# Re-timing of the AdaLN modulation dot products across attention and the output projection in `mla()`, with matching changes to pool placement and x prefetch

A Trainium2 kernel in Tile, reviewed for correctness before it was run.

## The reference

~~~python
import math
import jax, jax.numpy as jnp
from jax import lax
import numpy as np
D_MODEL = 1024
BATCH = 1
SEQ = 512
DEPTH = 2
GRID_W = 64
CTX_LEN = 256
N_MIXERS = 2
N_MLA_LAYERS = (DEPTH + N_MIXERS - 1) // N_MIXERS
N_POOL_LAYERS = DEPTH // N_MIXERS
MLA_HEADS = 8
QK_NOPE_DIM = 128
QK_ROPE_DIM = 64
V_HEAD_DIM = 128
Q_LORA_RANK = 384
KV_LORA_RANK = 256
MLA_IN_DIM = Q_LORA_RANK + KV_LORA_RANK + QK_ROPE_DIM
ROPE_THETA = 10000.0
Q_BLOCK = 128
POOL_WINDOWS = (2, 4, 8, 16)
N_POOL_GROUPS = 4
POOL_GROUP_DIM = D_MODEL // N_POOL_GROUPS
PEER_HEADS = 8
PEER_N_KEYS = 128
PEER_N_EXPERTS = PEER_N_KEYS * PEER_N_KEYS
PEER_QUERY_DIM = 256
PEER_HALF = PEER_QUERY_DIM // 2
PEER_TOPK = 16
PEER_BLOCK = 128
LN_EPS = 1e-5
RMS_EPS = 1e-6
DEEPNORM_ALPHA = (2.0 * DEPTH) ** 0.25
DEEPNORM_BETA = (8.0 * DEPTH) ** -0.25
N_MOD = 6
kernel_name = "hybrid_mla_pool_peer_prefix_dit"
def _layernorm(x, g, b):
    xf = x.astype(jnp.float32)
    mu = jnp.mean(xf, axis=-1, keepdims=True)
    var = jnp.mean(jnp.square(xf - mu), axis=-1, keepdims=True)
    return ((xf - mu) * lax.rsqrt(var + LN_EPS) * g + b).astype(x.dtype)
def _rmsnorm(x, g):
    xf = x.astype(jnp.float32)
    return (xf * lax.rsqrt(jnp.mean(jnp.square(xf), axis=-1, keepdims=True) + RMS_EPS) * g).astype(x.dtype)
def _axial_rope_tables(n_tokens):
    rows_n = n_tokens // GRID_W
    row = jnp.repeat(jnp.arange(rows_n), GRID_W).astype(jnp.float32)
    col = jnp.tile(jnp.arange(GRID_W), rows_n).astype(jnp.float32)
    n_freq = QK_ROPE_DIM // 4
    freqs = ROPE_THETA ** (-jnp.arange(n_freq, dtype=jnp.float32) / n_freq)
    ang = jnp.concatenate([row[:, None] * freqs, col[:, None] * freqs], axis=-1)
    return jnp.cos(ang), jnp.sin(ang)
def _apply_rope(x, cos, sin):
    half = x.shape[-1] // 2
    xf = x.astype(jnp.float32)
    x1, x2 = xf[..., :half], xf[..., half:]
    return jnp.concatenate([x1 * cos - x2 * sin, x1 * sin + x2 * cos], axis=-1).astype(x.dtype)
def _block_attention(q, k, v):
    b, s, h, dk = q.shape
    scale = dk ** -0.5
    qb = q.reshape(b, s // Q_BLOCK, Q_BLOCK, h, dk).transpose(1, 0, 2, 3, 4)
    def one(qblk):
        sc = jnp.einsum('bqhd,bkhd->bhqk', qblk, k, preferred_element_type=jnp.float32) * scale
        p = jax.nn.softmax(sc, axis=-1).astype(v.dtype)
        return jnp.einsum('bhqk,bkhd->bqhd', p, v)
    o = lax.map(one, qb)
    return o.transpose(1, 0, 2, 3, 4).reshape(b, s, h * v.shape[-1])
def _mla_qkv(h, rope, w_in, q_norm_g, kv_norm_g, w_uq, w_ukv, with_queries):
    b, l, _ = h.shape
    z = h @ w_in
    c_q = z[..., :Q_LORA_RANK]
    c_kv = z[..., Q_LORA_RANK:Q_LORA_RANK + KV_LORA_RANK]
    k_rope = z[..., Q_LORA_RANK + KV_LORA_RANK:]
    kv = (_rmsnorm(c_kv, kv_norm_g) @ w_ukv).reshape(b, l, MLA_HEADS, QK_NOPE_DIM + V_HEAD_DIM)
    k_nope, v = kv[..., :QK_NOPE_DIM], kv[..., QK_NOPE_DIM:]
    if rope is not None:
        cos, sin = rope
        k_rope = _apply_rope(k_rope, cos, sin)
    k = jnp.concatenate([k_nope, jnp.broadcast_to(k_rope[:, :, None, :], (b, l, MLA_HEADS, QK_ROPE_DIM))], axis=-1)
    if not with_queries:
        return None, k, v
    q = (_rmsnorm(c_q, q_norm_g) @ w_uq).reshape(b, l, MLA_HEADS, QK_NOPE_DIM + QK_ROPE_DIM)
    q_nope, q_rope = q[..., :QK_NOPE_DIM], q[..., QK_NOPE_DIM:]
    if rope is not None:
        q_rope = _apply_rope(q_rope, cos[:, None, :], sin[:, None, :])
    return jnp.concatenate([q_nope, q_rope], axis=-1), k, v
def _centred_mean_minus_self(x, window):
    b, l, ch = x.shape
    xf = x.astype(jnp.float32)
    cs = jnp.concatenate([jnp.zeros((b, 1, ch), jnp.float32), jnp.cumsum(xf, axis=1)], axis=1)
    t = jnp.arange(l)
    lo = jnp.clip(t - window // 2, 0, l)
    hi = jnp.clip(t + window // 2, 0, l)
    tot = jnp.take(cs, hi, axis=1) - jnp.take(cs, lo, axis=1)
    cnt = (hi - lo).astype(jnp.float32)[None, :, None]
    return (tot / cnt - xf).astype(x.dtype)
def _pool_mixer(h, w_in, w_grp, scale, w_out):
    b, l, _ = h.shape
    zg = (h @ w_in).reshape(b, l, N_POOL_GROUPS, POOL_GROUP_DIM)
    pooled = jnp.stack([_centred_mean_minus_self(zg[:, :, g], POOL_WINDOWS[g]) for g in range(N_POOL_GROUPS)], axis=2)
    y = jnp.einsum('blgc,gcd->blgd', pooled, w_grp).reshape(b, l, D_MODEL) * scale
    return y @ w_out
def _peer(h, w_q, k1, k2, u_tab, v_tab):
    b, l, d = h.shape
    q = (h @ w_q).reshape(b, l, PEER_HEADS, 2, PEER_HALF)
    s1 = jnp.einsum('blhc,hnc->blhn', q[..., 0, :], k1, preferred_element_type=jnp.float32)
    s2 = jnp.einsum('blhc,hnc->blhn', q[..., 1, :], k2, preferred_element_type=jnp.float32)
    v1, i1 = lax.top_k(s1, PEER_TOPK)
    v2, i2 = lax.top_k(s2, PEER_TOPK)
    cand_s = (v1[..., :, None] + v2[..., None, :]).reshape(b, l, PEER_HEADS, PEER_TOPK * PEER_TOPK)
    cand_i = (i1[..., :, None] * PEER_N_KEYS + i2[..., None, :]).reshape(b, l, PEER_HEADS, PEER_TOPK * PEER_TOPK)
    top_s, pos = lax.top_k(cand_s, PEER_TOPK)
    idx = jnp.take_along_axis(cand_i, pos, axis=-1)
    g = jax.nn.softmax(top_s, axis=-1).astype(h.dtype)
    n_blk = (b * l) // PEER_BLOCK
    n_sel = PEER_HEADS * PEER_TOPK
    hb = h.reshape(n_blk, PEER_BLOCK, d)
    ib = idx.reshape(n_blk, PEER_BLOCK, n_sel)
    gb = g.reshape(n_blk, PEER_BLOCK, n_sel)
    def one(args):
        hx, ix, gx = args
        u = jnp.take(u_tab, ix, axis=0)
        a = jax.nn.gelu(jnp.einsum('ted,td->te', u, hx), approximate=False)
        vv = jnp.take(v_tab, ix, axis=0)
        return jnp.einsum('te,ted->td', gx * a, vv)
    return lax.map(one, (hb, ib, gb)).reshape(b, l, d)
def _post_norm(x, y, gate, g, b):
    return _layernorm(DEEPNORM_ALPHA * x + gate * y, g, b)
def setup_inputs(seed: int = 0) -> dict:
    key = jax.random.key(seed)
    ks = jax.random.split(key, 24)
    nrm = lambda k, shp, s: jax.random.normal(k, shp, jnp.float32) * s
    D = D_MODEL
    return {
        "x": nrm(ks[0], (BATCH, SEQ, D), 1.0),
        "c": nrm(ks[1], (BATCH, D), 1.0),
        "ctx": nrm(ks[2], (BATCH, CTX_LEN, D), 1.0),
        "c_ctx": nrm(ks[3], (D,), 1.0),
        "w_mod": nrm(ks[4], (DEPTH, D, N_MOD * D), 0.5 * D ** -0.5),
        "b_mod": nrm(ks[5], (DEPTH, N_MOD * D), 0.02),
        "ln_g": 1.0 + nrm(ks[6], (DEPTH, 2, D), 0.05),
        "ln_b": nrm(ks[7], (DEPTH, 2, D), 0.02),
        "mla_w_in": nrm(ks[8], (N_MLA_LAYERS, D, MLA_IN_DIM), D ** -0.5),
        "mla_q_norm": 1.0 + nrm(ks[9], (N_MLA_LAYERS, Q_LORA_RANK), 0.05),
        "mla_kv_norm": 1.0 + nrm(ks[10], (N_MLA_LAYERS, KV_LORA_RANK), 0.05),
        "mla_w_uq": nrm(ks[11], (N_MLA_LAYERS, Q_LORA_RANK, MLA_HEADS * (QK_NOPE_DIM + QK_ROPE_DIM)), Q_LORA_RANK ** -0.5),
        "mla_w_ukv": nrm(ks[12], (N_MLA_LAYERS, KV_LORA_RANK, MLA_HEADS * (QK_NOPE_DIM + V_HEAD_DIM)), KV_LORA_RANK ** -0.5),
        "mla_w_o": nrm(ks[13], (N_MLA_LAYERS, MLA_HEADS * V_HEAD_DIM, D), DEEPNORM_BETA * (MLA_HEADS * V_HEAD_DIM) ** -0.5),
        "pool_w_in": nrm(ks[14], (N_POOL_LAYERS, D, D), D ** -0.5),
        "pool_w_grp": nrm(ks[15], (N_POOL_LAYERS, N_POOL_GROUPS, POOL_GROUP_DIM, POOL_GROUP_DIM), POOL_GROUP_DIM ** -0.5),
        "pool_scale": 1.0 + nrm(ks[16], (N_POOL_LAYERS, D), 0.1),
        "pool_w_out": nrm(ks[17], (N_POOL_LAYERS, D, D), DEEPNORM_BETA * D ** -0.5),
        "peer_w_q": nrm(ks[18], (DEPTH, D, PEER_HEADS * PEER_QUERY_DIM), D ** -0.5),
        "peer_k1": nrm(ks[19], (DEPTH, PEER_HEADS, PEER_N_KEYS, PEER_HALF), PEER_HALF ** -0.5),
        "peer_k2": nrm(ks[20], (DEPTH, PEER_HEADS, PEER_N_KEYS, PEER_HALF), PEER_HALF ** -0.5),
        "peer_u": nrm(ks[21], (DEPTH, PEER_N_EXPERTS, D), D ** -0.5),
        "peer_v": nrm(ks[22], (DEPTH, PEER_N_EXPERTS, D), DEEPNORM_BETA),
    }
def reference(x, c, ctx, c_ctx, w_mod, b_mod, ln_g, ln_b, mla_w_in, mla_q_norm, mla_kv_norm, mla_w_uq, mla_w_ukv, mla_w_o,
              pool_w_in, pool_w_grp, pool_scale, pool_w_out, peer_w_q, peer_k1, peer_k2, peer_u, peer_v):
    b, s, _ = x.shape
    rope = _axial_rope_tables(s)
    silu_c = jax.nn.silu(c)
    silu_ctx = jax.nn.silu(c_ctx)
    for i in range(DEPTH):
        mixer = i % N_MIXERS
        j = i // N_MIXERS
        ctx_needed = any(k % N_MIXERS == 0 for k in range(i + 1, DEPTH))
        ml = (silu_c @ w_mod[i] + b_mod[i])[:, None, :]
        mc = silu_ctx @ w_mod[i] + b_mod[i]
        sh1, sc1, g1, sh2, sc2, g2 = jnp.split(ml, N_MOD, axis=-1)
        csh1, csc1, cg1, csh2, csc2, cg2 = jnp.split(mc, N_MOD, axis=-1)
        hx = x * (1.0 + sc1) + sh1
        hc = ctx * (1.0 + csc1) + csh1
        if mixer == 0:
            w = (mla_w_in[j], mla_q_norm[j], mla_kv_norm[j], mla_w_uq[j], mla_w_ukv[j])
            q, k, v = _mla_qkv(hx, rope, *w, True)
            qc, kc, vc = _mla_qkv(hc, None, *w, ctx_needed)
            y = _block_attention(q, jnp.concatenate([k, kc], axis=1), jnp.concatenate([v, vc], axis=1)) @ mla_w_o[j]
            if ctx_needed:
                yc = _block_attention(qc, kc, vc) @ mla_w_o[j]
        else:
            w = (pool_w_in[j], pool_w_grp[j], pool_scale[j], pool_w_out[j])
            y = _pool_mixer(hx, *w)
            if ctx_needed:
                yc = _pool_mixer(hc, *w)
        pw = (peer_w_q[i], peer_k1[i], peer_k2[i], peer_u[i], peer_v[i])
        x = _post_norm(x, y, g1, ln_g[i, 0], ln_b[i, 0])
        x = _post_norm(x, _peer(x * (1.0 + sc2) + sh2, *pw), g2, ln_g[i, 1], ln_b[i, 1])
        if ctx_needed:
            ctx = _post_norm(ctx, yc, cg1, ln_g[i, 0], ln_b[i, 0])
            ctx = _post_norm(ctx, _peer(ctx * (1.0 + csc2) + csh2, *pw), cg2, ln_g[i, 1], ln_b[i, 1])
    return x
_drawn_inputs = setup_inputs
def setup_inputs(seed=0):
    import zlib
    import numpy as np
    out = dict(_drawn_inputs(seed))
    spreads = {}
    factors = {'ctx': 8.0,
     'c_ctx': 4.011,
     'b_mod': 3.244,
     'mla_q_norm': 8.0,
     'mla_kv_norm': 8.0,
     'mla_w_uq': 4.507,
     'pool_scale': 5.064}
    for name, (base, spread) in spreads.items():
        noise = np.random.default_rng([zlib.crc32(name.encode()), seed]).standard_normal(out[name].shape)
        drawn = base * np.exp(spread * noise) if base else spread * noise
        out[name] = __import__('jax').numpy.asarray(drawn.astype(out[name].dtype))
    for name, factor in factors.items():
        out[name] = (out[name] * factor).astype(out[name].dtype)
    return out
~~~

## The kernel before

This version read memory that it had not written, or went out of bounds:

~~~text
RuntimeError: Attempt to read data for sbuf tensor mcol1_79 (id: 10) accessed memory that's partially uninitialized
~~~

Parts that the change does not touch are left out, as marked.

~~~python
import math
from contextlib import ExitStack
import numpy as np
import concourse.bass as bass
import concourse.tile as tile
from concourse import mybir
from concourse._compat import with_exitstack
from concourse.masks import make_identity
F32 = mybir.dt.float32
BF = mybir.dt.bfloat16
F16 = mybir.dt.float16
I32 = mybir.dt.int32
U32 = mybir.dt.uint32
R32 = mybir.dt.float32r
AF = mybir.ActivationFunctionType
OP = mybir.AluOpType
AX = mybir.AxisListType
PS = bass.MemoryType.PSUM
D = 1024
S = 512
C = 256
L = S + C
NT = S // 128
H = 8
DC = D // 128
QR, KR, RD = 384, 256, 64
DK = 192
NEXP = 16384
TK = 16
NSEL = H * TK
ALPHA = 4.0 ** 0.25
NC_ = 80
ND = 3
TD = ND * 128
GT = 16
GS = 32768.0
CUT = (0, 36, 82, 128)
CMAX = 46
NS = 58
WINDOWS = (2, 4, 8, 16)
# ... lines 41 to 43 left out
def body(ctx: ExitStack, tc, A):
    nc = tc.nc
    ctx.enter_context(tc.manual_schedule())
    const = ctx.enter_context(tc.tile_pool(name="const", bufs=1))
    small = ctx.enter_context(tc.tile_pool(name="small", bufs=4))
    x_mid = [tc.dram_tile([128, NT, D], F32, name=f"x_mid{l}") for l in range(2)]
    x_out = tc.dram_tile([128, NT, D], F32, name="x_out")
    ident = const.tile([128, 128], F32, name="ident")
    make_identity(nc, ident)
    eps = const.tile([128, 3], F32, name="eps")
    nc.vector.memset(eps[:, 0:1], 1e-5)
    nc.vector.memset(eps[:, 1:2], 1e-6)
    rep = const.tile([128, 128, GT], F16, name="rep")
    nc.gpsimd.iota(rep, pattern=[[1, 128], [0, GT]], base=0, channel_multiplier=0,
                   allow_small_or_imprecise_dtypes=True)
    mcol = [const.tile([128, 6, DC], F32, name=f"mcol{l}") for l in range(2)]
    mctx = const.tile([128, 2, DC], F32, name="mctx")
    lncol = const.tile([128, 2, 2, 2, DC], F32, name="lncol")
    nc.gpsimd.dma_start(lncol, A["lncol"])
    coef = const.tile([128, 3, 2, DC], F32, name="coef")
    class Pool:
        def __init__(self, name, side=None, **kw):
            self.cm = tc.tile_pool(name=name, bufs=1, **({"side": side} if side else {}), **kw)
            self.p = self.cm.__enter__()
        def tile(self, *a, **kw):
            return self.p.tile(*a, **kw)
# ... lines 70 to 73 left out
    def mm3(out, a, b, first, last):
        nc.tensor.matmul(out, a[0], b[0], start=first, stop=False)
        nc.tensor.matmul(out, a[0], b[1], start=False, stop=False)
        nc.tensor.matmul(out, a[1], b[0], start=False, stop=last)
    def split(hi, lo, src):
        nc.scalar.copy(hi, src)
        nc.vector.tensor_tensor(lo, src, hi.bitcast(F32), op=OP.subtract)
    def row_form(psum, dst, col):
        for half in range(2):
            p = psum.tile([128, 512], F32, name="tr")
# ... lines 84 to 87 left out
    def load_ln(ln, l, s):
        nc.sync.dma_start(ln[:, 0, :], bcast(A["ln_g"][l, s], D))
        nc.sync.dma_start(ln[:, 1, :], bcast(A["ln_b"][l, s], D))
    def fold(i, l, s, ml, v):
        nc.vector.tensor_tensor(coef[:, i, 0, :], lncol[:, l, s, 0, :], mcol[ml][:, v + 1, :], op=OP.mult)
        nc.vector.tensor_tensor(coef[:, i, 1, :], lncol[:, l, s, 1, :], mcol[ml][:, v + 1, :], op=OP.mult)
        nc.vector.tensor_tensor(coef[:, i, 1, :], coef[:, i, 1, :], mcol[ml][:, v, :], op=OP.add)
    def norm_begin(wk, y, gate):
        r = wk.tile([128, D], F32, name="nr", bufs=3)
        nc.vector.tensor_tensor(r, y, gate, op=OP.mult)
        return r
    def norm_end(wk, x, r):
        nc.vector.scalar_tensor_tensor(r, x, ALPHA, r, op0=OP.mult, op1=OP.add)
        st = small.tile([128, 2, 6], F32, name="st")
        for k in range(2):
            nc.vector.bn_stats(st[:, k, :], r[:, k * 512:(k + 1) * 512])
        mv = small.tile([128, 4], F32, name="mv")
# ... lines 105 to 110 left out
    def affine(wk, xn, ln, dst, engines):
        o = wk.tile([128, D], F32, name="xo", bufs=1)
        engines[0].tensor_tensor(o, xn, ln[:, 0, :], op=OP.mult)
        engines[1].tensor_tensor(o, o, ln[:, 1, :], op=OP.add)
        nc.gpsimd.dma_start(dst, o)
    def to_hT(psum, dst, xn, i):
        for half in range(2):
            p = psum.tile([128, 512], F32, name="tr")
# ... lines 119 to 121 left out
            for k in range(4):
                c = half * 4 + k
                src = p[:, k * 128:(k + 1) * 128]
                if half:
                    nc.vector.tensor_scalar(dst[:, c, :], src, coef[:, i, 0, c:c + 1], coef[:, i, 1, c:c + 1],
                                            op0=OP.mult, op1=OP.add)
                else:
                    nc.scalar.activation(dst[:, c, :], src, AF.Identity, scale=coef[:, i, 0, c:c + 1],
                                         bias=coef[:, i, 1, c:c + 1])
    WQ = 3
    class Route:
        def __init__(self, l, side):
            self.l, self.side = l, side
            self.keep = Pool("keep", side=side)
            self.ids = self.keep.tile([128, 2, NT, H, TK], F32, name="ids")
            self.T = self.keep.tile([128, NT, H, TK], F32, name="T")
            self.pool = Pool("route", side=side)
            self.hT = self.pool.tile([128, DC, S], F32, name="h2T")
            self.kT = self.pool.tile([128, 2 * H, 128], F32, name="kT")
            self.wq = {}
        def fetch(self):
            for hh in range(WQ):
                self.load(hh)
            nc.sync.dma_start(self.kT, A["peer_k"][self.l])
        def begin(self, p):
            self.q = {}
# ... lines 148 to 155 left out
        def q_copy(self, hh, p):
            self.q[hh] = self.pool.tile([128, S], F32, name="qT", bufs=2)
            nc.scalar.copy(self.q[hh], p)
            self.load(hh + WQ)
        def load(self, hh):
            if hh < 2 * H:
                self.wq[hh] = self.pool.tile([128, DC, 128], F32, name="wq", bufs=WQ)
                nc.sync.dma_start(self.wq[hh], A["peer_w_q"][self.l, hh])
    def mla():
        scale = DK ** -0.5
        m1 = Pool("m1")
        sc_c = m1.tile([128, D], F32, name="sc_c")
        sc_x = m1.tile([128, D], F32, name="sc_x")
        bm = m1.tile([128, 2, 6, DC], F32, name="bm")
        def mod_load(l, v, ch):
            w = m1.tile([128, D], F32, name="wmod", bufs=4)
            nc.sync.dma_start(w, A["w_mod"][l, v, ch])
            return w
        def dot(w, s, dst, keep=False):
            o = w
            if keep:
                o = m1.tile([128, D], F32, name="mscr")
            nc.vector.scalar_tensor_tensor(o, w, 1.0, s, op0=OP.mult, op1=OP.mult, accum_out=dst)
        qg = m1.tile([128, 3], F32, name="qg")
        kg = m1.tile([128, 2], F32, name="kg")
        rope = m1.tile([128, 2, NT, 32], F32, name="rope")
        m2 = Pool("m2")
        cqT = [m2.tile([128, 3, S], R32, name=f"cqT{k}") for k in range(2)]
        ckvT = [m2.tile([128, 2, L], R32, name=f"ckvT{k}") for k in range(2)]
        krH = m2.tile([128, L], R32, name="krH")
        krS = m2.tile([128, L], R32, name="krS")
        qrH = m2.tile([128, H, S], R32, name="qrH")
        qrL = m2.tile([128, 4, S], R32, name="qrL")
        vt = m2.tile([128, L // 128, D], F32, name="vt")
        ps = Pool("psZ", space=PS)
        def bank(side=False):
            return ps.tile([128, 512], F32, name="c" if side else "b", bufs=2 if side else 6)
        wv = Pool("mv")
        vw = vt[:, 4:6, :]
        rw = vt[:, 2:4, :].rearrange("p a b -> p (a b)")[:, :3 * 512].rearrange("p (a b) -> p a b", a=3)
        vwh = [wv.tile([128, 2, D], R32, name=f"vw{k}") for k in range(2)]
        rwh = [wv.tile([128, 3, 512], R32, name=f"rw{k}") for k in range(2)]
        ss = wv.tile([128, 2, L // 128], F32, name="ss")
        mv = wv.tile([128, L // 128, 2], F32, name="zmv")
        zst = [wv.tile([128, 2, 6], F32, name=f"zst{k}") for k in range(2)]
        junk = wv.tile([128, QR], F32, name="junq")
        nc.vector.memset(ss[:, 0, :], 1.0)
        zside = [wv.tile([128, 640], F32, name=f"zn{k}") for k in range(2)]
        kside = [wv.tile([128, 2, RD], F32, name=f"kr{k}") for k in range(2)]
        zp = Pool("z")
        zA = [bank() for _ in range(NT)]
        zB = [bank() for _ in range(NT // 2)]
        zC = [bank(True) for _ in range(2)]
        ld = {}
        def z_load(c):
            if c >= DC:
                return
            w0, w1 = first if c == 0 else (mod_load(0, 0, c), mod_load(0, 1, c))
            h_ = zp.tile([128, L], F32, name="hz", bufs=3)
            nc.sync.dma_start(h_[:, :S], A["xT"][:, c, :])
            wi = zp.tile([128, 704], F32, name="wi", bufs=4)
            nc.sync.dma_start(wi, A["mla_w_in"][c * 128:(c + 1) * 128, :])
            if c == 0:
                nc.sync.dma_start(sc_x, bcast(A["c_ctx"], D))
            nc.sync.dma_start(h_[:, S:], A["ctxT"][:, c, :])
            ld[c] = (w0, w1, h_, wi)
        nc.sync.dma_start(sc_c, bcast(A["c"], D))
        first = [mod_load(0, v, 0) for v in range(2)]
        nc.sync.dma_start(bm, A["b_mod"])
        nc.scalar.activation(sc_c, sc_c, AF.Silu)
        z_load(0)
        nc.sync.dma_start(qg, A["mla_q_norm"])
        nc.sync.dma_start(kg, A["mla_kv_norm"])
        nc.sync.dma_start(rope, A["rope"])
        z_load(1)
        for c in range(DC):
            w0, w1, h_, wi = ld.pop(c)
            for v, w in ((0, w0), (1, w1)):
                dot(w, sc_c, mcol[0][:, v, c:c + 1], keep=True)
            if c:
                for v, w in ((0, w0), (1, w1)):
                    dot(w, sc_x, mctx[:, v, c:c + 1])
            z_load(c + 2)
            if c == 2:
                nc.sync.dma_start(vw, A["w_v"])
                nc.sync.dma_start(rw, A["w_qr"])
            if c in (4, 5):
                split(vwh[0][:, c - 4], vwh[1][:, c - 4], vw[:, c - 4])
            if c == 6:
                split(rwh[0], rwh[1], rw)
            if c == 0:
                for v in (1, 4):
                    nc.vector.tensor_scalar(bm[:, :, v, :], bm[:, :, v, :], 1.0, None, op0=OP.add)
            nc.vector.tensor_tensor(mcol[0][:, 0:2, c], mcol[0][:, 0:2, c], bm[:, 0, 0:2, c], op=OP.add)
            nc.scalar.activation(h_[:, :S], h_[:, :S], AF.Identity, scale=mcol[0][:, 1, c:c + 1],
                                 bias=mcol[0][:, 0, c:c + 1])
            if c == 0:
                nc.scalar.activation(sc_x, sc_x, AF.Silu)
                for v, w in ((0, w0), (1, w1)):
                    dot(w, sc_x, mctx[:, v, c:c + 1])
            nc.vector.tensor_tensor(mctx[:, :, c], mctx[:, :, c], bm[:, 0, 0:2, c], op=OP.add)
            nc.scalar.activation(h_[:, S:], h_[:, S:], AF.Identity, scale=mctx[:, 1, c:c + 1],
                                 bias=mctx[:, 0, c:c + 1])
# ... lines 259 to 272 left out
        nc.scalar.activation(eps[:, 2:3], eps[:, 1:2], AF.Sqrt)
        wp = Pool("mw")
        zs, krs = {}, {}
        def rotate(dst, src, t, heads):
# ... lines 277 to 279 left out
            tmp = wp.tile([128, 4, H, 32], F32, name="rtmp", bufs=2)
# ... lines 281 to 285 left out
            nc.vector.tensor_tensor(dst[:, :, :32], t1, t2, op=OP.subtract)
            nc.vector.tensor_tensor(dst[:, :, 32:], t3, t4, op=OP.add)
        parts = {}
        order = (4, 5, 0, 1, 2, 3)
        def turn(dst, col, tiles, src, gain):
# ... lines 291 to 294 left out
            if gain is None:
                w = slice(col, col + n)
                nc.scalar.copy(krH[:, w], p[:, :n])
                nc.scalar.copy(krS[:64, w], p[:64, :n])
                nc.vector.tensor_tensor(krS[64:, w], p[64:, :n], krH[64:, w].bitcast(F32), op=OP.subtract)
            else:
                nc.scalar.activation(dst[0][:, col:col + n], p[:, :n], AF.Copy, scale=gain)
                nc.vector.scalar_tensor_tensor(dst[1][:, col:col + n], p[:, :n], gain,
                                               dst[0][:, col:col + n].bitcast(F32), op0=OP.mult, op1=OP.subtract)
        hraw, hw, qk = {}, {}, {}
        def head_load(h):
            if h < H:
                w = m2.tile([128, 5, 128], F32, name="hw", bufs=2)
                nc.sync.dma_start(w, A["w_head"][h])
                hraw[h] = w
        def head_split(h):
            if h < H:
                hw[h] = [m2.tile([128, 5, 128], R32, name=f"hw{k}") for k in range(2)]
                split(hw[h][0], hw[h][1], hraw.pop(h))
                head_load(h + 2)
        def project(h, part, p):
            w = hw[h]
            if part == 0:
                qk[h] = ([m2.tile([128, S], R32, name=f"qn{k}", bufs=2) for k in range(2)],
                         [m2.tile([128, L], R32, name=f"kn{k}", bufs=2) for k in range(2)])
                for k in range(3):
                    mm3(p, [w[0][:, k], w[1][:, k]], [cqT[0][:, k], cqT[1][:, k]], k == 0, k == 2)
                split(qk[h][0][0], qk[h][0][1], p)
            else:
                c = slice(0, 512) if part == 1 else slice(512, L)
                n = c.stop - c.start
                for k in range(2):
                    mm3(p[:, :n], [w[0][:, 3 + k], w[1][:, 3 + k]], [ckvT[0][:, k, c], ckvT[1][:, k, c]],
                        k == 0, k == 1)
                split(qk[h][1][0][:, c], qk[h][1][1][:, c], p[:, :n])
        head_load(0)
        head_load(1)
        units = [(0, v, ch) for v in (2, 3, 4, 5) for ch in range(DC)] + \
                [(1, v, ch) for v in range(6) for ch in range(DC)]
        queue = []
        def unit_load():
            if units:
                u = units.pop(0)
                queue.append((u, mod_load(*u)))
        def unit():
            if queue:
                (l, v, ch), w = queue.pop(0)
                dot(w, sc_c, mcol[l][:, v, ch:ch + 1])
                unit_load()
        for _ in range(3):
            unit_load()
        def v_tile(t, n=1, side=False):
            for half in range(2):
                p = bank(side)
                for k in range(2):
                    a = [x[:, k, t * 128:(t + 1) * 128] for x in ckvT]
# ... lines 351 to 354 left out
        for tiles in ((4, 5), (0, 1, 2, 3)):
            for t in tiles:
                if t < NT:
                    b = zB[t // 2][:, t % 2 * 256:t % 2 * 256 + 192]
                    parts[t] = [zA[t][:, QR:512], b[:, :128], b[:, 128:]]
                else:
                    b = zC[t - NT]
                    parts[t] = [b[:, :128], b[:, 128:256], b[:, 256:320]]
# ... lines 363 to 369 left out
            if tiles[0] == 0:
                v_tile(4, 0, True)
            w = slice(tiles[0], tiles[-1] + 1)
            nc.vector.tensor_tensor(ss[:, 1, w], mv[:, w, 0], mv[:, w, 0], op=OP.mult)
            nc.vector.tensor_tensor(ss[:, 1, w], ss[:, 1, w], mv[:, w, 1], op=OP.add)
            nc.scalar.activation(ss[:, 0:2, w], ss[:, 0:2, w], AF.Sqrt, bias=eps[:, 1:2])
            nc.vector.reciprocal(ss[:, 0:2, w], ss[:, 0:2, w])
            for t in tiles:
                z = zs[t] = wp.tile([128, 640], F32, name="zn", bufs=4) if t < NT else zside[t - NT]
# ... lines 379 to 385 left out
            for t in tiles:
                kr = krs[t] = wp.tile([128, 2, RD], F32, name="kr", bufs=4) if t < NT else kside[t - NT]
                if t < NT:
                    rotate(kr[:, 0:1, :], parts[t][2][:, None, :], t, 1)
                else:
                    nc.scalar.copy(kr[:, 0, :], parts[t][2])
                nc.scalar.copy(kr[:, 1, :], kr[:, 0, :])
            col = S if tiles[0] >= NT else 0
            for k in range(2):
                turn([ckvT[0][:, k], ckvT[1][:, k]], col, tiles,
# ... lines 396 to 403 left out
        def q_rope(t):
# ... lines 405 to 407 left out
            qr = qrs[t] = wp.tile([128, H, 2, RD], F32, name="qr", bufs=2)
            rotate(qr[:, :, 0, :], p.rearrange("p (h e) -> p h e", h=H), t, H)
            nc.scalar.copy(qr[:, :, 1, :], qr[:, :, 0, :])
        def q_turn(t):
            qr = qrs.pop(t)
            ts = slice(t * 128, (t + 1) * 128)
            for part in range(2):
                p = bank()
# ... lines 416 to 420 left out
                nc.scalar.copy(q, p)
                for r, w in ((0, slice(0, 64)), (1, slice(64, 128))):
                    nc.vector.tensor_tensor(qrL[w, 2 * part:2 * part + 2, ts], p[w, r::2, :],
                                            q[w, r::2, :].bitcast(F32), op=OP.subtract)
# ... lines 425 to 449 left out
        ps.close()
        mO = Pool("mO", side="right")
        wo = {}
        def wo_load(h):
            if h < H:
                wo[h] = mO.tile([128, D], F32, name="wo", bufs=4)
                nc.sync.dma_start(wo[h], A["mla_w_o"][h * 128:(h + 1) * 128, :])
        O = mO.tile([128, NT, D], F32, name="O")
        at = Pool("att")
        pa = Pool("psT", space=PS)
        steps = [(h, t) for h in range(H) for t in range(NT)]
        Sx, Px, PTx, sums = {}, {}, {}, {}
        def scores(i):
            h, t = steps[i]
            tok = slice(t * 128, (t + 1) * 128)
            q, k = qk[h]
            r0 = 64 * (h % 2)
            p = pa.tile([128, 1024], F32, name="s", bufs=2)
            for n0, n1 in ((0, 512), (512, L)):
                mm3(p[:, n0:n1], [x[:, tok] for x in q], [x[:, n0:n1] for x in k], True, False)
                mm(p[:, n0:n1], qrH[:, h, tok], krS[:, n0:n1], False, False)
                mm(p[:, n0:n1], qrL[r0:r0 + 64, h // 2, tok], krH[r0:r0 + 64, n0:n1], False, True)
            mx = sums[i] = small.tile([128, 4], F32, name="mx", bufs=6)
            nc.vector.reduce_max(mx[:, 0:1], p[:, :L], axis=AX.X)
            nc.vector.tensor_scalar(mx[:, 1:2], mx[:, 0:1], -scale, None, op0=OP.mult)
            Sx[i] = p
        def soft(i):
            p, mx = Sx.pop(i), sums[i]
            P = Px[i] = at.tile([128, L], F32, name="P", bufs=3)
            nc.scalar.activation(P, p[:, :L], AF.Exp, scale=scale, bias=mx[:, 1:2], accum_out=mx[:, 2:3])
        def turn_p(i):
            P = Px.pop(i)
            pt = pa.tile([128, 1024], F32, name="pt")
            for k in range(L // 128):
                nc.tensor.transpose(pt[:, k * 128:(k + 1) * 128], P[:, k * 128:(k + 1) * 128], ident)
            PT = PTx[i] = at.tile([128, L // 128, 128], F32, name="PT", bufs=2)
            nc.scalar.copy(PT.rearrange("p a b -> p (a b)"), pt[:, :L])
        def weigh(i):
            h, t = steps[i]
            PT, mx = PTx.pop(i), sums.pop(i)
            po = pa.tile([128, 512], F32, name="po")[:, :128]
            for k in range(L // 128):
# ... lines 492 to 494 left out
        def projection(j):
            h, part = divmod(j + 1, 4)
            if part < 3 and h + 1 < H:
                project(h + 1, part, pa.tile([128, 512], F32, name="qk"))
# ... lines 499 to 503 left out
        for i, (h, t) in enumerate(steps):
            turn_p(i)
            if i + 2 < len(steps):
                scores(i + 2)
            projection(i)
            weigh(i)
            if i + 2 < len(steps):
                soft(i + 2)
            if t == 2:
                head_split(h + 2)
            if 6 <= i < 10:
                wo_load(i - 6)
            want = 6 + min(56, (i + 1) * 56 // 30)
            while done < want:
                unit()
                done += 1
        while False:
            unit()
        for l in range(2):
            v = slice(2, 6) if l == 0 else slice(0, 6)
            nc.vector.tensor_tensor(mcol[l][:, v, :], mcol[l][:, v, :], bm[:, l, v, :], op=OP.add)
        fold(0, 0, 0, 0, 3)
        fold(1, 0, 1, 1, 0)
        fold(2, 1, 0, 1, 3)
        pa.close()
        at.close()
        m2.close()
        m1.close()
        rt = Route(0, "left")
        wk = Pool("mn", side="right")
        pw = Pool("psW", space=PS)
        grow = wk.tile([128, D], F32, name="grow")
        ln = wk.tile([128, 2, D], F32, name="ln")
        load_ln(ln, 0, 0)
        xr = {}
        for t in range(NT):
            xr[t] = wk.tile([128, D], F32, name="xr", bufs=3)
            nc.sync.dma_start(xr[t], A["x"][t * 128:(t + 1) * 128, :])
            if t == 2:
                break
        class PT_:
            def tile(self, shape, dt, name):
                return pw.tile(shape, dt, name="tr", bufs=4)
        tr = PT_()
        OT = {}
        def o_turn(t):
            OT[t] = [wk.tile([128, H, 128], R32, name=f"OT{k}", bufs=2) for k in range(2)]
            for half in range(2):
                p = tr.tile([128, 512], F32, name="tr")
# ... lines 553 to 557 left out
        woh = [[wk.tile([128, D], R32, name=f"wo{k}{h}") for k in range(2)] for h in range(H)]
        def y_tile(t):
            y = pw.tile([128, 1024], F32, name="y", bufs=2)
            for h in range(H):
                if t == 0:
                    split(woh[h][0], woh[h][1], wo.pop(h))
                    wo_load(h + 4)
                for half in range(2):
                    w = slice(half * 512, (half + 1) * 512)
                    mm3(y[:, w], [x[:, h, :] for x in OT[t]], [x[:, w] for x in woh[h]], h == 0, h == H - 1)
            return y
        def y_norm(t, y):
            r = norm_begin(wk, y, grow)
            xn[t] = norm_end(wk, xr[t], r)
            affine(wk, xn[t], ln, x_mid[0][:, t, :], (nc.gpsimd, nc.gpsimd))
        o_turn(0)
        for t in range(NT):
            if t + 1 < NT:
                o_turn(t + 1)
            if t == 0:
                row_form(tr, grow, mcol[0][:, 2, :])
            y = y_tile(t)
            if t == 0:
                rt.fetch()
            if t == 1:
                xr[3] = wk.tile([128, D], F32, name="xr", bufs=3)
                nc.sync.dma_start(xr[3], A["x"][3 * 128:, :])
            if t:
                to_hT(tr, rt.hT[:, :, (t - 1) * 128:t * 128], xn[t - 1], 0)
            y_norm(t, y)
        start = rt.begin(pw.tile([128, 1024], F32, name="y", bufs=2))
        next(start)
        to_hT(tr, rt.hT[:, :, 3 * 128:], xn[3], 0)
        next(start)
        pw.close()
        wk.close()
        mO.close()
        return rt
    def pool_mixer(fin):
        dG, pu, rows_at = fin.dG, fin.psU, fin.rows_at
        win = [rows_at(c, 1)[:, 0, :] for c in range(DC)]
        hf = {3: fin.hf}
        z = fin.flat[:, :NT * D].rearrange("p (t d) -> p t d", t=NT)
        band = fin.flat[:, NT * D:NT * D + 4 * 3 * 144].rearrange("p (g v n) -> p g v n", g=4, v=3)
        nc.sync.dma_start(band, A["band"])
        fin.rest()
        pw = Pool("psP", space=PS)
        class TR:
            def tile(self, shape, dt, name):
                return pw.tile(shape, dt, name="tr", bufs=2)
        tr = TR()
        zp = Pool("pmZ", side="right")
        wh, hq = {}, {}
        def halves(src, name, bufs):
            x = [zp.tile([128, D], R32, name=f"{name}{k}", bufs=bufs) for k in range(2)]
            split(x[0], x[1], src)
            return x
        def z_tile(t, hook):
            if t == 3:
                ps = [pu.tile([128, 512], F32, name=n) for n in ("pA", "pG")]
            else:
                p = pw.tile([128, 1024], F32, name="y", bufs=2)
                ps = [p[:, :512], p[:, 512:]]
            h_ = hf.pop(t)
            hh = hq.pop(t, None)
            for c in range(DC):
                if c == (5 if t == 3 else 3):
                    hook()
                k = c - 1 if t == 3 and c < 5 else c if t != 3 else -1
                if k >= 0 and k not in wh:
                    wh[k] = halves(win[k], f"w{k}", 1)
                for half in range(2):
                    w = slice(half * 512, (half + 1) * 512)
                    if t == 3:
                        mm(ps[half], h_[:, c, :], win[c][:, w], c == 0, c == DC - 1)
                    else:
                        mm3(ps[half], [x[:, c * 128:(c + 1) * 128] for x in hh], [x[:, w] for x in wh[c]],
                            c == 0, c == DC - 1)
# ... lines 636 to 638 left out
        for i, t in enumerate(order):
            if i + 1 < NT:
                xn = fin.tile(order[i + 1])
# ... lines 642 to 648 left out
        fin.close()
        mX = Pool("pmX", side="left")
        yT = [mX.tile([128, DC, S], R32, name=f"yT{k}") for k in range(2)]
        wout = [mX.tile([128, DC, D], R32, name=f"wout{k}") for k in range(2)]
        wg = rows_at(12, 2).rearrange("p a (b n) -> p (a b) n", n=256)
        nc.sync.dma_start(wg, A["pool_w_grp"].rearrange("g (c p) n -> p (g c) n", p=128))
        pT = rows_at(8, 4).rearrange("p a (b n) -> p (a b) n", n=S)
        psc = mX.tile([128, DC], F32, name="psc")
        nc.sync.dma_start(psc, A["pool_scale"])
        raw = win
        for c in range(DC):
            nc.sync.dma_start(raw[c], A["pool_w_out"][c * 128:(c + 1) * 128, :])
        for c in range(DC):
            p = tr.tile([128, 512], F32, name="tr")
            for t in range(NT):
                lo, hi = max(0, t * 128 - 8), min(S, t * 128 + 136)
                nc.tensor.matmul(p[:, lo:hi], z[:, t, c * 128:(c + 1) * 128],
                                 band[:, c // 2, (t > 0) + (t == NT - 1), lo - (t * 128 - 8):hi - (t * 128 - 8)],
                                 start=t == 0, stop=t == NT - 1, skip_group_check=True)
            nc.scalar.copy(pT[:, c, :], p)
        for c in range(DC):
            g, k = divmod(c, 2)
            p = tr.tile([128, 512], F32, name="tr")
# ... lines 672 to 677 left out
        dG.close()
        rt = Route(1, "right")
        rt.fetch()
        wk = Pool("pn", side="left")
        grow = wk.tile([128, D], F32, name="grow")
        ln = wk.tile([128, 2, D], F32, name="ln")
        load_ln(ln, 1, 0)
        xr = {}
        def x_load(t):
            if t < NT:
                xr[t] = wk.tile([128, D], F32, name="xr", bufs=2)
                nc.sync.dma_start(xr[t], x_out[:, t, :])
        x_load(0)
        x_load(1)
        row_form(tr, grow, mcol[1][:, 2, :])
        xn = {}
        for t in range(NT):
            y = pw.tile([128, 1024], F32, name="y", bufs=2)
            for half in range(2):
                w = slice(half * 512, (half + 1) * 512)
                for c in range(DC):
                    mm3(y[:, w], [x[:, c, t * 128:(t + 1) * 128] for x in yT], [x[:, c, w] for x in wout],
# ... lines 700 to 702 left out
            r = norm_begin(wk, y, grow)
            xn[t] = norm_end(wk, xr[t], r)
            x_load(t + 2)
            affine(wk, xn[t], ln, x_mid[1][:, t, :], (nc.gpsimd, nc.gpsimd))
        start = rt.begin(pw.tile([128, 1024], F32, name="y", bufs=2))
# ... lines 708 to 715 left out
    def spread_rows(count, pre, lead, end):
        spec = []
        for b in range(end):
            u = pre + 2 <= b + lead < 128
            g = count[b]
            spec.append((3.88 + 3.88 * u + 1.25 * g, 2.15 + 1.2 * u + 2.9 * g, 1.48 + 1.48 * u))
        u = 0.5
        while True:
            x = [max(0.0, min((u * p - n) / 1.18, (0.9 * p - d) / 1.47)) for p, n, d in spec]
            if sum(x) >= 2 * NSEL:
                break
            u += 0.005
        goal, t = [], 0.0
        for v in x:
            t += v
            goal.append(min(2 * NSEL, int(t)))
        goal[-1] = 2 * NSEL
        return goal + [2 * NSEL] * (128 - end)
# ... lines 734 to 744 left out
    def peer(rt):
        l, X = rt.l, rt.side
        Y = "right" if X == "left" else "left"
        dG = Pool("gates", side=Y)
        ring = dG.tile([128, NS, TD], F32, name="ring")
        flat = ring.rearrange("p a b -> p (a b)")
        pp = Pool("peer", side=Y)
        d1 = Pool("dense1", side=Y)
        hH = pp.tile([128, DC, TD], R32, name="hH")
        hL = pp.tile([128, DC, TD], R32, name="hL")
        h2g = pp.tile([128, D], F32, name="h2g", tag="ga")
        I1T = pp.tile([128, TD], F16, name="I1T")
        I2T = pp.tile([128, TD], F16, name="I2T")
        gT = pp.tile([128, 2, TD], F16, name="gT")
        idx = pp.tile([128, NSEL], I32, name="idx")
        ga = pp.tile([128, NSEL], F32, name="ga_")
        wa = pp.tile([128, NSEL], F32, name="wa")
        psU = Pool("psU", space=PS)
        psA = Pool("psA", space=PS)
        hT, kT, wqs = rt.hT, rt.kT, rt.wq
        ids, T = rt.ids, rt.T
        qp = Pool("routeB", side=X)
        NB = 128
        PRE = NS - CUT[1]
        LEAD = 3
        GEND = 120
# ... lines 771 to 779 left out
        def fetch(n):
            while st["fetch"] < min(n, len(seq)):
                kind, b, k = seq[st["fetch"]]
                r = d1.tile([128, 512], F32, name="raw", bufs=6)
                src = A["peer_uT"] if kind == "U" else A["peer_v"]
                nc.sync.dma_start(r, src[l, b, :, k * 512:(k + 1) * 512])
                raw[st["fetch"]] = r
                st["fetch"] += 1
        def prep(n):
            while st["prep"] < min(n, len(seq)):
                i = st["prep"]
                r = raw.pop(i)
                h_ = d1.tile([128, 512], R32, name="hi", bufs=5)
                l_ = d1.tile([128, 512], R32, name="lo", bufs=5)
# ... lines 794 to 798 left out
        def u_block(b, hook=None):
            p = psU.tile([128, 512], F32, name="pG" if b < PRE + 2 and b % 2 else "pA")
            for k in range(2):
                i = pos_of["U", b, k]
                fetch(i + 6)
                prep(i + 4)
                h_, l_ = HL.pop(i)
                for c in range(4):
                    cc, w = 4 * k + c, slice(c * 128, (c + 1) * 128)
                    mm3(p[:, :TD], (h_[:, w], l_[:, w]), (hH[:, cc, :], hL[:, cc, :]), cc == 0, cc == DC - 1)
                if k == 0 and hook:
# ... lines 810 to 812 left out
            else:
                gel[b] = d2.tile([128, TD], F32, name="gel", bufs=2)
# ... lines 815 to 824 left out
        def score(hh, qT, between=None):
            p = psA.tile([128, 512], F32, name="mm", bufs=4)
# ... lines 827 to 833 left out
            I[hh] = qp.tile([128, NT, TK], U32, name="I", bufs=2)
            top16([(V[hh][:, t, :], I[hh][:, t, :], s_[:, t, :]) for t in range(NT)])
            Ib[hh] = qp.tile([128, NT, TK], BF, name="Ib", bufs=4)
            nc.scalar.copy(Ib[hh], I[hh])
        def pairs(h):
            V1, V2 = V.pop(2 * h), V.pop(2 * h + 1)
            cand = part(1280 + h % 2 * 320, (NT, NC_))
            nc.vector.tensor_tensor(cand[:, :, 0:16], V1[:, :, 0:1].to_broadcast([128, NT, 16]), V2, op=OP.add)
            nc.vector.tensor_tensor(cand[:, :, 16:72].rearrange("p h (a b) -> p h a b", b=8),
                                    V1[:, :, 1:8, None].to_broadcast([128, NT, 7, 8]),
                                    V2[:, :, None, 0:8].to_broadcast([128, NT, 7, 8]), op=OP.add)
            nc.vector.tensor_tensor(cand[:, :, 72:80], V1[:, :, 8:16], V2[:, :, 0:1].to_broadcast([128, NT, 8]),
                                    op=OP.add)
            P = qp.tile([128, NT, TK], U32, name="P", bufs=2)
            top16([(T[:, t, h, :], P[:, t, :], cand[:, t, :]) for t in range(NT)])
            pu = qp.tile([128, NT, TK], U32, name="pu")
# ... lines 850 to 862 left out
            ab = qp.tile([128, 2, NT, TK], BF, name="ab", bufs=2)
# ... lines 864 to 882 left out
        def gather_rows(half):
            p = psA.tile([128, 512], F32, name="mm", bufs=4)
# ... lines 885 to 889 left out
        for hh in range(2 * H):
            if hh not in rt.q:
                p = psA.tile([128, 512], F32, name="mm", bufs=4)
# ... lines 893 to 931 left out
        sm = qp.tile([128, NT, H], F32, name="sm")
# ... lines 933 to 938 left out
        def route(t):
# ... lines 940 to 942 left out
            if t < ND:
                ts = slice(t * 128, (t + 1) * 128)
                p = psA.tile([128, 512], F32, name="mm", bufs=4)
# ... lines 946 to 965 left out
        acc = [psAcc.tile([128, 2, 512], F32, name=f"acc{t}") for t in range(ND)]
        def w_mul(b):
            Wt[b] = d2.tile([128, TD], F32, name="W", bufs=2)
            nc.vector.tensor_tensor(Wt[b], gel.pop(b), ring[:, b % NS, :], op=OP.mult)
        def w_hi(b):
            wh = d2.tile([128, TD], R32, name="WH", bufs=3)
            nc.scalar.copy(wh, Wt[b])
            WHL[b] = [wh]
        def w_lo(b):
            wl = d2.tile([128, TD], R32, name="WL", bufs=3)
# ... lines 976 to 1000 left out
        NG = TD // GT
        oh = {}
        def g_oh(c, g):
            ts, n = slice(g * GT, (g + 1) * GT), CUT[c + 1] - CUT[c]
            o1 = d2.tile([128, 128, GT], F16, name="oh1", bufs=2)
            nc.vector.tensor_tensor(o1, I1T[:, None, ts].to_broadcast([128, 128, GT]), rep, op=OP.is_equal)
            eq = d2.tile([128, CMAX, GT], F16, name="eq2", bufs=1)[:, :n]
            nc.vector.tensor_tensor(eq, I2T[:, None, ts].to_broadcast([128, n, GT]), rep[:, CUT[c]:CUT[c + 1], :],
                                    op=OP.is_equal)
            o2 = d2.tile([128, 2, CMAX, GT], F16, name="oh2", bufs=2)[:, :, :n]
# ... lines 1011 to 1013 left out
        def g_mm(c, g, half):
# ... lines 1015 to 1019 left out
            else:
                p = psU.tile([128, 512], F32, name="pG")
# ... lines 1022 to 1057 left out
        aa = gpp.tile([128, NSEL], F32, name="aa")
        accg = []
        rows, step = {}, {"i": 0, "f": 0}
        def g_fetch(n):
            while step["f"] < min(n, 2 * NSEL):
                i = step["f"]
                r = gpp.tile([128, D], F32, name="row", bufs=4)
# ... lines 1065 to 1069 left out
        def g_step():
# ... lines 1071 to 1073 left out
            if i < NSEL:
                nc.vector.scalar_tensor_tensor(r, r, 1.0, h2g, op0=OP.mult, op1=OP.mult,
                                               accum_out=aa[:, i:i + 1])
                if i == NSEL - 1:
                    nc.scalar.activation(wa, aa, AF.Gelu)
                    nc.vector.tensor_tensor(wa, wa, ga, op=OP.mult)
                    accg.append(pp.tile([128, D], F32, name="accg", tag="ga"))
# ... lines 1081 to 1088 left out
        class Fin:
# ... lines 1090 to 1100 left out
            def tile(self, *a, **kw):
                if len(a) > 1:
                    return psU.tile([128, 512], F32, name="pG")
# ... lines 1104 to 1118 left out
            def finish(self):
                v = {}
                def begin(t):
                    r = self.r[t] = self.wk.tile([128, D], F32, name="nr", bufs=3)
                    v[t] = small.tile([128, 6], F32, name="fv")
# ... lines 1124 to 1148 left out
                root = small.tile([128, 1], F32, name="root")
# ... lines 1150 to 1234 left out
def _constants():
    n_freq = RD // 4
    row = np.repeat(np.arange(S // 64), 64).astype(np.float32)
    col = np.tile(np.arange(64), S // 64).astype(np.float32)
# ... lines 1239 to 1254 left out
def kernel(**inputs):
# ... lines 1256 to 1294 left out
    A = {n: nc.dram_tensor(f"in_{n}_dram", a.shape, mybir.dt.from_np(a.dtype), kind="ExternalInput").ap()
         for n, a in arrays.items()}
    A["peer_v"] = A["peer_v_rows"].rearrange("(l b p) d -> l b p d", l=2, b=128)
    A["out"] = nc.dram_tensor("out_0_dram", (S, D), F32, kind="ExternalOutput").ap()
# ... lines 1299 to 1303 left out
~~~

## The change

Apart from layer 0's v 0 and 1, the modulation vectors of both layers come from 64 streamed dot products before and during attention, plus 16 more for layer 1's last two vectors. Those 16 move into the output-projection loop, where their weight tiles reuse the four `wo` slots once the output weights have been split. `sc_c` and `bm` move to a right-side pool `ml` that outlives `m1`, because the late dot products still read `sc_c` and the bias add after them reads `bm`. The residual-row prefetch drops from three buffers to two to pay for that space, and `fold(2, ...)` moves behind the late dot products.

~~~diff
--- before.py
+++ after.py
@@ -163,11 +163,12 @@
                 nc.sync.dma_start(self.wq[hh], A["peer_w_q"][self.l, hh])
     def mla():
         scale = DK ** -0.5
         m1 = Pool("m1")
-        sc_c = m1.tile([128, D], F32, name="sc_c")
+        ml = Pool("ml", side="right")
+        sc_c = ml.tile([128, D], F32, name="sc_c")
         sc_x = m1.tile([128, D], F32, name="sc_x")
-        bm = m1.tile([128, 2, 6, DC], F32, name="bm")
+        bm = ml.tile([128, 2, 6, DC], F32, name="bm")
         def mod_load(l, v, ch):
             w = m1.tile([128, D], F32, name="wmod", bufs=4)
             nc.sync.dma_start(w, A["w_mod"][l, v, ch])
             return w
@@ -329,14 +330,28 @@
                 split(qk[h][1][0][:, c], qk[h][1][1][:, c], p[:, :n])
         head_load(0)
         head_load(1)
         units = [(0, v, ch) for v in (2, 3, 4, 5) for ch in range(DC)] + \
-                [(1, v, ch) for v in range(6) for ch in range(DC)]
+                [(1, v, ch) for v in range(4) for ch in range(DC)]
         queue = []
         def unit_load():
             if units:
                 u = units.pop(0)
                 queue.append((u, mod_load(*u)))
+        late = [(v, ch) for v in (4, 5) for ch in range(DC)]
+        lateq = []
+        def late_load():
+            if late:
+                v, ch = late.pop(0)
+                w = mO.tile([128, D], F32, name="wo", bufs=4)
+                nc.sync.dma_start(w, A["w_mod"][1, v, ch])
+                lateq.append((v, ch, w))
+        def late_unit(n):
+            for _ in range(n):
+                if lateq:
+                    v, ch, w = lateq.pop(0)
+                    dot(w, sc_c, mcol[1][:, v, ch:ch + 1])
+                    late_load()
         def unit():
             if queue:
                 (l, v, ch), w = queue.pop(0)
                 dot(w, sc_c, mcol[l][:, v, ch:ch + 1])
@@ -512,20 +527,19 @@
             if t == 2:
                 head_split(h + 2)
             if 6 <= i < 10:
                 wo_load(i - 6)
-            want = 6 + min(56, (i + 1) * 56 // 30)
+            want = 6 + min(58, (i + 1) * 58 // 30)
             while done < want:
                 unit()
                 done += 1
-        while False:
+        while queue:
             unit()
         for l in range(2):
-            v = slice(2, 6) if l == 0 else slice(0, 6)
+            v = slice(2, 6) if l == 0 else slice(0, 4)
             nc.vector.tensor_tensor(mcol[l][:, v, :], mcol[l][:, v, :], bm[:, l, v, :], op=OP.add)
         fold(0, 0, 0, 0, 3)
         fold(1, 0, 1, 1, 0)
-        fold(2, 1, 0, 1, 3)
         pa.close()
         at.close()
         m2.close()
         m1.close()
@@ -535,13 +549,14 @@
         grow = wk.tile([128, D], F32, name="grow")
         ln = wk.tile([128, 2, D], F32, name="ln")
         load_ln(ln, 0, 0)
         xr = {}
-        for t in range(NT):
-            xr[t] = wk.tile([128, D], F32, name="xr", bufs=3)
-            nc.sync.dma_start(xr[t], A["x"][t * 128:(t + 1) * 128, :])
-            if t == 2:
-                break
+        def x_load(t):
+            if t < NT:
+                xr[t] = wk.tile([128, D], F32, name="xr", bufs=2)
+                nc.sync.dma_start(xr[t], A["x"][t * 128:(t + 1) * 128, :])
+        x_load(0)
+        x_load(1)
         class PT_:
             def tile(self, shape, dt, name):
                 return pw.tile(shape, dt, name="tr", bufs=4)
         tr = PT_()
@@ -573,26 +588,33 @@
         o_turn(0)
         for t in range(NT):
             if t + 1 < NT:
                 o_turn(t + 1)
+            if t:
+                late_unit(4)
             if t == 0:
                 row_form(tr, grow, mcol[0][:, 2, :])
             y = y_tile(t)
             if t == 0:
                 rt.fetch()
-            if t == 1:
-                xr[3] = wk.tile([128, D], F32, name="xr", bufs=3)
-                nc.sync.dma_start(xr[3], A["x"][3 * 128:, :])
+                for _ in range(4):
+                    late_load()
             if t:
                 to_hT(tr, rt.hT[:, :, (t - 1) * 128:t * 128], xn[t - 1], 0)
+                late_unit(2)
             y_norm(t, y)
+            x_load(t + 2)
+        v = slice(4, 6)
+        nc.vector.tensor_tensor(mcol[1][:, v, :], mcol[1][:, v, :], bm[:, 1, v, :], op=OP.add)
+        fold(2, 1, 0, 1, 3)
         start = rt.begin(pw.tile([128, 1024], F32, name="y", bufs=2))
         next(start)
         to_hT(tr, rt.hT[:, :, 3 * 128:], xn[3], 0)
         next(start)
         pw.close()
         wk.close()
         mO.close()
+        ml.close()
         return rt
     def pool_mixer(fin):
         dG, pu, rows_at = fin.dG, fin.psU, fin.rows_at
         win = [rows_at(c, 1)[:, 0, :] for c in range(DC)]
~~~

## The check

The check is the build for the chip, then a run in the instruction-level simulator with its race detector on. The run must end, and the outputs must be finite and agree with the reference within bounds. The ways it can end:

A. it passes
B. a data race: two accesses to the same memory (SBUF, PSUM or DRAM) that nothing orders, a PSUM bank conflict among them
C. a semaphore race: a wait that different increments can meet, or an increment or clear that is not ordered with a wait and can change what the wait sees
D. deadlock or hang: instructions wait on each other for ever, whether the build finds the cycle, the simulator stops, or the run times out
E. NaN or inf turns up in an output or on the way
F. wrong values: finite, but they differ from the reference by more than the check allows
G. a read of memory that was never written or still holds another tile's data, or an access out of bounds
H. the build refuses the kernel: no space, an operand or instruction that the hardware rules do not allow, or a check of the builder such as low-precision accumulation
I. the chip stops the program with an error

## The review, before the run

**Coverage of `mcol` (the earlier fault).** The old code had 80 units, a target of 62 and `while False`, so columns of `mcol[1]` were never written.
- `units` now holds 32 entries for layer 0 (v 2..5) and 32 for layer 1 (v 0..3), 64 in all. The pacing target is 6 + 58 = 64.
- Whatever the hidden initial `done` is, `while queue: unit()` drains the remainder. Each call pops one entry and `unit_load` refills from a finite list, so the loop ends.
- The bias add then reads `slice(2, 6)` of layer 0 and `slice(0, 4)` of layer 1. Layer 0's v 0 and 1 are written and biased in the z loop.

**Late units.** `late` has 2 × 8 = 16 entries.
- Four are loaded at t = 0. Each of t = 1, 2, 3 calls `late_unit(4)` and `late_unit(2)`.
- Pops run 6, 12, then 16, with the last `late_unit(2)` finding `lateq` empty. Loads reach 16 at the twelfth pop.
- All of `mcol[1][:, 4:6, :]` is therefore written before the bias add after the loop.
- `fold(2, 1, 0, 1, 3)` reads v = 4 and v = 3 after both are complete. `fold(1, 0, 1, 1, 0)` needs only v = 0 and 1, so it may stay early.
- `bm` received its +1 on v = 1 and 4 for both layers at c = 0.

**`wo` slots.** There are four slots.
- During `y_tile(0)`, heads 0..3 are popped and split and heads 4..7 are loaded and split. `late_load` is first called after that function returns, so no `wo` tile has a reader later in the program.
- Each later `late_load` follows the `dot` that frees its slot, so at most four tiles are live.
- The `dot` writes in place (`o = w`). The next DMA must wait for it, and Tile tracks that.
- `mO` is assigned after the closure is defined but before its first call.

**Sync queue order.** The order is x 0 and 1, wo 4..7, `rt.fetch`, late 0..3, x 2, late 4..9, x 3, late 10..15. Each DMA waits only on work earlier in program order. The vector dots wait only on DMAs issued earlier. No cycle appears.

**`xr` with two buffers.** `x_load(t + 2)` follows `y_norm(t)`, whose `norm_end` reads `xr[t]`. Were the returned `xn[t]` the `xr` tile itself, `to_hT` in the next trip would still hold the slot. `pool_mixer` already runs the same pattern with two buffers and issues `x_load` even before `affine`, so `xn` is evidently the `nr` tile.

**Pool lifetimes.** `ml` opens first on the right, then `mO`, then `mn`. They close `wk`, `mO`, `ml`, which is stack order. `dot` touches `m1` only with `keep=True`, so late dots are legal after `m1.close()`. `peer` opens its right-side pools after `mla` has returned.

**Space (least trusted place).** `ml` takes 4096 + 384 = 4480 bytes per partition.
- In the z and attention phases the total is unchanged, since the bytes only move sides.
- In the projection phase the right side holds `ml` 4480 and `mO` 32768. `mn` holds about 118784: `grow` 4096, `ln` 8192, `xr` 8192, `OT` 16384, `woh` 65536, `nr` 12288, `xo` 4096.
- The route pools on the left hold about 47104, and the constants and small tiles about 6400.
- The sum is about 209.5 thousand bytes. The Trainium skill's SBUF page gives about 208 KiB (212992 bytes) usable.
- The growth over the preceding version is only 384 bytes, because dropping one `xr` buffer returns 4096. A few kilobytes should remain, although some allocations are out of view.

**Other points.**
- PSUM tiles and matmul groups are unchanged.
- The dot-product arithmetic is the same instruction on the same dtypes, with the same `w_mod` indexing as `mod_load`.
- `coef[:, 2]` has no reader before `mla` returns in the code shown.

Chances: A 0.89, B 0.01, C 0.01, D 0.02, E 0.01, F 0.02, G 0.01, H 0.03, I 0.00.

Forecast: A

## The result

The version passed the check.

## Why

The run before fixes the starting point. It stopped on `mcol1_79` as "partially uninitialized". Its `units` list had 32 entries for layer 0 and 48 for layer 1, 80 in all, while the pacing target was `6 + min(56, ...)`, 62, and the drain was `while False`. If `done` counts every `unit()` call (its first value is left out), 30 layer 1 dots were made. That leaves v = 3 at ch 6 and 7 and all of v = 4 and 5 unwritten, yet the bias add read `slice(0, 6)`.

**Early columns.** The list now has 32 + 32 = 64 entries and the target is 6 + 58 = 64. `while queue: unit()` makes the count certain whatever `done` starts at. Each call pops one entry and refills from a finite list. The bias add reads only `slice(0, 4)` of layer 1. Leaving `slice(0, 6)` there would repeat the earlier error (not run).

**Late columns.** `late` has 16 entries. Four are loaded in trip t = 0. Trips 1, 2 and 3 can pop 4 + 2 each, so pops reach 6, 12 and 16, and loads reach 16 at the twelfth pop. The add over `slice(4, 6)` and `fold(2, 1, 0, 1, 3)` come after the loop. That fold reads v = 4, so leaving it at its old place would have read unwritten columns (not run).

**The operands.** The late dots read `sc_c` and the last add reads `bm`, both after `m1.close()`. Both now live in `ml`, which closes after `mO`. Had they stayed in `m1`, the left-side `Route` could have lain on their bytes, and its loads would have had to wait for the late dots (not run).

**The four `wo` slots.** In code order, `y_tile(0)` splits heads 0 to 3, loads and splits 4 to 7, and only then does `late_load` run four times. Later, `late_load` follows the `dot` that last uses its slot. Suppose instead that the four loads stood before `y_tile(0)`. Late tiles 0 to 3 would take the slots of heads 0 to 3. Later in code order would come the load and split of head 4, then the dot on late tile 0 in trip t = 1. The head 4 load would wait for that dot. If `manual_schedule()` keeps code order, as its name suggests, the dot would stand behind the head 4 split in the vector queue, and that split waits for the load. That would be a deadlock (not run).

**`xr` with two buffers.** `x_load(t + 2)` follows `y_norm(t, y)`, whose `norm_end` contains the visible read of `xr[t]`. Tile makes the new DMA wait for that slot's accessors.

**Space.** `ml` adds 4096 + 384 = 4480 bytes per partition to the projection phase, and the dropped `xr` buffer returns 4096. The net growth is 384 bytes, and the build accepted it.

The evidence does not settle how much room is left, whether the drain loop ever runs, or whether the move saves time.

## On a chip

A simulator pass does not show the accuracy of the chip's activations: the Trainium skill's page on ScalarE activation LUTs says `exp` comes from a piecewise cubic with errors up to 165 ULP measured on inputs in [1,2), and nothing shown says whether the simulator models that. Nothing shown gives a chip timing either, so the gain from moving 16 dots into the projection loop is open.

## The review in hindsight

The forecast was right. What decided it was counting writers against readers for both halves of `mcol[1]`: 64 units with a real drain before `slice(0, 4)`, and "Pops run 6, 12, then 16" before `slice(4, 6)` and the moved `fold`. The slot argument, that `late_load` is first called after `y_tile(0)` returns, closed the most plausible deadlock.

One step was weaker than it needed to be. For `xr` the review inferred from the pattern in `pool_mixer` that `xn` is "evidently" the `nr` tile, since the end of `norm_end` is left out. Queue order would have closed the hang without it. If `xn[0]` were the `xr` tile, the load of x 2 would wait for `to_hT` in trip t = 1. The first four late dots of that trip use tiles loaded earlier on the sync queue, and the next two come after `to_hT`, so nothing waits in a circle.

The space sum was given as approximate, and naming it the least trusted place was fair. The comparison with the preceding version, a growth of 384 bytes, was the stronger of its two arguments.

## What to carry to other kernels

When work is moved from one loop to a later one, count the writes of each column in both loops and match every reader's slice to the writes already made at that point; the run before failed where a slice was wider than the work done. Drain a paced queue by its own emptiness, so that a pacing constant does not decide how many of the writes are made. When late work borrows a tag's slots, check in code order that the previous tiles' last readers come before the first borrowed write, and that every operand's pool outlives its new last reader.
